# A change to a kernel

A Trainium2 kernel in Tile for eight cores. Each change is traced through the code before it is run; then its result is given, and at the end why.

## The inputs

From the reference program:

~~~python
D_MODEL = 1024
BATCH = 1
SEQ = 1024
DEPTH = 1
N_MIXERS = 2
MLSTM_HEADS = 4
MLSTM_DQK = D_MODEL // (2 * MLSTM_HEADS)
MLSTM_DV = D_MODEL // MLSTM_HEADS
MLSTM_QK = MLSTM_HEADS * MLSTM_DQK
MLSTM_V = MLSTM_HEADS * MLSTM_DV
MLSTM_IN = 2 * MLSTM_QK + 2 * MLSTM_V + 2 * MLSTM_HEADS
CHUNK = 64
SCONV_WIDTH = D_MODEL
CONV_K = 3
D_FF = 2816
EPS = 1e-6
kernel_name = "xlstm_shortconv_convffn_hybrid"
_drawn_inputs = setup_float32
def setup_float32(seed: int = 0) -> dict:
    key = jax.random.key(0)
    ks = jax.random.split(key, 24)
    f32 = jnp.float32
    def nrm(k, shape, scale):
        return jax.random.normal(k, shape, f32) * scale
    def gain(k, shape):
        return 1.0 + 0.02 * jax.random.normal(k, shape, f32)
    b_i = 0.1 * jax.random.normal(ks[3], (MLSTM_HEADS,), f32)
    b_f = 3.0 + 0.5 * jax.random.normal(ks[4], (MLSTM_HEADS,), f32)
    return {
        "x": jax.random.normal(ks[0], (BATCH, SEQ, D_MODEL), f32),
        "l0_norm_mix": gain(ks[1], (D_MODEL,)),
        "l0_mlstm_w_in": nrm(ks[2], (D_MODEL, MLSTM_IN), D_MODEL ** -0.5),
        "l0_mlstm_b_gates": jnp.concatenate([b_i, b_f]),
        "l0_mlstm_head_norm": gain(ks[5], (MLSTM_HEADS, MLSTM_DV)),
        "l0_mlstm_w_out": nrm(ks[6], (MLSTM_V, D_MODEL), MLSTM_V ** -0.5),
        "l0_norm_ffn": gain(ks[7], (D_MODEL,)),
        "l0_ffn_w_up": nrm(ks[8], (D_MODEL, 2 * D_FF), D_MODEL ** -0.5),
        "l0_ffn_conv_w": nrm(ks[9], (CONV_K, 2 * D_FF), CONV_K ** -0.5),
        "l0_ffn_conv_b": nrm(ks[10], (2 * D_FF,), 0.02),
        "l0_ffn_w_down": nrm(ks[11], (D_FF, D_MODEL), D_FF ** -0.5),
        "l1_norm_mix": gain(ks[12], (D_MODEL,)),
        "l1_sconv_w_in": nrm(ks[13], (D_MODEL, 3 * SCONV_WIDTH), D_MODEL ** -0.5),
        "l1_sconv_conv_w": nrm(ks[14], (CONV_K, SCONV_WIDTH), CONV_K ** -0.5),
        "l1_sconv_conv_b": nrm(ks[15], (SCONV_WIDTH,), 0.02),
        "l1_sconv_w_out": nrm(ks[16], (SCONV_WIDTH, D_MODEL), SCONV_WIDTH ** -0.5),
        "l1_norm_ffn": gain(ks[17], (D_MODEL,)),
        "l1_ffn_w_up": nrm(ks[18], (D_MODEL, 2 * D_FF), D_MODEL ** -0.5),
        "l1_ffn_conv_w": nrm(ks[19], (CONV_K, 2 * D_FF), CONV_K ** -0.5),
        "l1_ffn_conv_b": nrm(ks[20], (2 * D_FF,), 0.02),
        "l1_ffn_w_down": nrm(ks[21], (D_FF, D_MODEL), D_FF ** -0.5),
        "final_norm": gain(ks[22], (D_MODEL,)),
    }
def setup_float32(seed=0):
    import zlib
    import numpy as np
    out = dict(_drawn_inputs(seed))
    spreads = {}
    factors = {'l0_mlstm_head_norm': 5.104,
     'l0_norm_ffn': 4.199,
     'l0_ffn_conv_b': 4.31,
     'final_norm': 2.818}
    for name, (base, spread) in spreads.items():
        noise = np.random.default_rng([zlib.crc32(name.encode()), seed]).standard_normal(out[name].shape)
        drawn = base * np.exp(spread * noise) if base else spread * noise
        out[name] = __import__('jax').numpy.asarray(drawn.astype(out[name].dtype))
    for name, factor in factors.items():
        out[name] = (out[name] * factor).astype(out[name].dtype)
    return out
def setup_inputs():
    return {k: jnp.asarray(v).astype(jnp.bfloat16) for k, v in setup_float32(0).items()}
~~~

## The kernel

This version passes the check below. Parts that the changes do not touch are left out, as marked.

~~~python
from concourse import mybir, bass
from concourse.libnrt import PhysicalAddress, get_dma_mask_from_physical, logical_to_physical_core_id
from concourse.masks import make_identity
BF = mybir.dt.bfloat16
F32 = mybir.dt.float32
ALU = mybir.AluOpType
ACT = mybir.ActivationFunctionType
EPS = 1e-6
FF = 2816
Q = FF // 4
def input_shard_spec():
    quarter = ("core_b", "hbm")
    return {"x": (None, "core_a", None), "l0_mlstm_head_norm": (quarter, None)}
def _arms(tc):
    for arm in tc.SwitchCoreId([mybir.EngineType.Pool], n=512):
        lg = arm.logical
        base = lg - lg % 8
        phys = [logical_to_physical_core_id(base + r, arm.node_id_4, trn_type="TRN2") for r in range(8)]
        yield lg % 8, phys
def _send(tc, cc, sem, plan):
    for r, phys in _arms(tc):
        todo = plan(r)
        taken = 0
        transfers = []
        for dst_rank, n_eng, pieces in todo:
            legal = get_dma_mask_from_physical(phys[r], phys[dst_rank]) & ~taken
            engines = [e for e in range(16) if legal >> e & 1][:n_eng]
            assert len(engines) == n_eng
            mask = sum(1 << e for e in engines)
            taken |= mask
            pa = PhysicalAddress.from_phys(phys[dst_rank])
            transfers.append(bass.RemoteDMATransfer(
                dma_engine_mask=mask,
                pieces=[([src], [bass.Dst(dst, rid=pa.rid, pnc=pa.pnc, write_sem=sem.sem)]) for src, dst in pieces],
            ))
        if transfers:
            cc.remote_dma_fused(transfers)
def kernel(tc, ins, outs):
    nc = tc.nc
    out = outs[0]
    x = ins["x"]
    w_in = ins["l0_mlstm_w_in"]
    w_up = ins["l0_ffn_w_up"]
    w_down = ins["l0_ffn_w_down"]
    V, S, G, T, Y = nc.vector, nc.scalar, nc.gpsimd, nc.tensor, nc.sync
    with (
        tc.sbuf_pool(name="const", bufs=1) as cp,
        tc.sbuf_pool(name="work", bufs=2) as wk,
        tc.psum_pool(name="ps", bufs=8) as pp,
    ):
        def ps(name="ps"):
            return pp.tile([128, 512], F32, name=name, tag="ps")
        xr = cp.tile([128, 4, 1024], BF, name="xr", tag="A1")
# ... lines 54 to 68 stand in the diff
        stR = cp.tile([128, 260], BF, name="stR")
        hsR = [cp.tile([128, 4, 2, 64], BF, name=f"hsR{j}") for j in range(2)]
        x2R = [cp.tile([128, 4, 8, 64], BF, name=f"x2R{j}") for j in range(2)]
        haR = cp.tile([128, 16], BF, name="haR")
        acR = [cp.tile([128, 22, 64], BF, name=f"acR{j}") for j in range(2)]
        gaR = [cp.tile([128, 4, 1024], BF, name=f"gaR{j}") for j in range(2)]
        shared = [stR[:], haR[:]] + [t[:] for t in hsR + x2R + acR + gaR]
        idb = cp.tile([128, 128], BF, name="idb")
        make_identity(nc, idb[:])
        idf = cp.tile([128, 128], F32, name="idf")
        make_identity(nc, idf[:])
        onesf = cp.tile([128, 128], F32, name="onesf")
        V.memset(onesf[:], 1.0)
        onesn = cp.tile([128, 128], BF, name="onesn")
        V.memset(onesn[:], 1.0 / 1024.0)
        zrow = cp.tile([128, 512], BF, name="zrow")
        V.memset(zrow[:], 0.0)
        triu = cp.tile([128, 128], F32, name="triu")
        G.affine_select(out=triu[:], in_=onesf[:], pattern=[[1, 128]], compare_op=ALU.is_ge, fill=0.0, base=0, channel_multiplier=-1)
        nflag = cp.tile([128, 8], F32, name="nflag")
# ... lines 89 to 121 stand in the diff
            V.tensor_copy(wup[0:1, lo:lo + 4, 0:769:768], gate.rearrange("p (k c) -> p k c", k=4))
            for k in range(lo, lo + 4):
                Y.dma_start(out=wup[:, k, 0:Q], in_=uv[:, k, bass.ds(hq * Q, Q)])
                Y.dma_start(out=wup[:, k, Q + 64:2 * Q], in_=uv[:, k, bass.ds(hq * Q + FF, 640)])
            if lo == 0:
                Y.dma_start(out=wup[:, :, Q:Q + 64], in_=uv[:, :, bass.ds(hq * Q + (FF + 640), 64)])
        cw = cp.tile([44, 128], BF, name="cw")
        cwd = ins["l0_ffn_conv_w"].rearrange("t (g c) -> t g c", g=2)
        cbd = ins["l0_ffn_conv_b"].rearrange("(g c) -> g c", g=2)
        for g in range(2):
            for t in range(4):
                src = cwd[t, g] if t < 3 else cbd[g]
                Y.dma_start(out=cw[t * 10 + g * 5:t * 10 + g * 5 + 5, :], in_=src[bass.ds(hq * Q, 640)].rearrange("(i c) -> i c", c=128))
            Y.dma_start(out=cw[40:43, g * 64:g * 64 + 64], in_=cwd[:, g, bass.ds(hq * Q + 640, 64)])
            Y.dma_start(out=cw[43:44, g * 64:g * 64 + 64], in_=cbd[g:g + 1, bass.ds(hq * Q + 640, 64)])
        wdn = cp.tile([128, 22, 1024], BF, name="wdn")
        def load_down(hs, gate):
            V.tensor_copy(wdn[0:1, hs[0] * 5:hs[-1] * 5 + 5, 0:1], gate[:, 0:5 * len(hs)].unsqueeze(2))
            for h in hs:
                for i in range(5):
                    Y.dma_start(out=wdn[:, h * 5 + i, :], in_=w_down[h * Q + i * 128:h * Q + i * 128 + 128, :])
                p0 = (h % 2) * 64
                Y.dma_start(out=wdn[p0:p0 + 64, 20 + h // 2, :], in_=w_down[h * Q + 640:h * Q + 704, :])
        with tc.collective(replica_groups=[list(range(8))], shared_outs=shared, sems=16) as cc, tc.manual_schedule():
            sems = list(cc.sems)
            def warm(n):
                wp = ps("wp")
# ... lines 149 to 158 stand in the diff
            st = cp.tile([128, 260], BF, name="st")
            V.memset(st[:, 257:258], 0.0)
            lf = cp.tile([128, 5], F32, name="lf")
            V.memset(lf[:, 4:5], 0.0)
            lfp = cp.tile([128, 5], F32, name="lfp")
            V.memset(lfp[:, 0:1], 0.0)
            ssq = cp.tile([128, 4], F32, name="ssq")
            xg = cp.tile([128, 8, 512], BF, name="xg", tag="A2")
            gz = pp.tile([128, 4, 8], F32, name="gz", tag="ps")
            def blk(a):
                return slice(a * 128, a * 128 + 128)
# ... lines 170 to 175 stand in the diff
                pt = pp.tile([128, 8, 128], BF, name="pt", tag="ps")
                pt3 = pt
                if a == 3:
                    pt3 = pp.tile([128, 8, 128], BF, name="pt", tag="ps")
                for k in range(8):
                    T.transpose((pt if k < 5 else pt3)[:, k, :], xr[:, a, k * 128:(k + 1) * 128], idb[:])
                nv = 8 if a < 3 else 5
                if a == 3:
                    r = cp.tile([128, 4], F32, name="r")
                    rsqrt(r[:], ssq[:], 128)
                V.tensor_tensor(out=xg[:, 0:nv, blk(a)], in0=pt[:, 0:nv], in1=gcol[:, 0:nv].unsqueeze(2).to_broadcast([128, nv, 128]), op=ALU.mult)
                for k in range(nv, 8):
# ... lines 188 to 219 stand in the diff
            nb = cp.tile([128, 5], F32, name="nb")
# ... lines 221 to 235 stand in the diff
            kv_evict(1)
            V.tensor_tensor(out=st[:, 258:260].bitcast(F32), in0=mx[:, 0:1], in1=nb[:, 4:5], op=ALU.subtract)
            ws = cp.tile([128, 4], F32, name="ws")
            S.activation(ws[:], gs[:], ACT.Exp, bias=mx[:, 1:2])
            kw = cp.tile([128, 4, 128], BF, name="kw")
            def weigh(c):
                V.tensor_scalar(out=kw[:, c, :], in0=kr[:, c, :], scalar1=ws[:, c:c + 1], scalar2=None, op0=ALU.mult)
            kv(3, full)
            weigh(0)
            weigh(1)
            kv_evict(2)
            weigh(2)
# ... lines 248 to 253 stand in the diff
                    lo = max(t0, c * 128)
                    n = t0 + 256 - lo
                    dm = cp.tile([128, n], BF, name=f"dm{j}{c}")
                    S.activation(dm[:], mbc[:, lo:lo + n], ACT.Exp, bias=gs[:, c:c + 1], scale=-1.0)
                    if c >= 2 * j:
                        G.affine_select(out=dm[:, 0:128], in_=dm[:, 0:128], pattern=[[1, 128]], compare_op=ALU.is_ge, fill=0.0, base=0, channel_multiplier=-1)
                    dms[j, c] = (dm, lo, n)
            stp = ps("stp")
            kT = cp.tile([128, 512], BF, name="kT")
            pkt = pp.tile([128, 512], BF, name="pkt", tag="ps")
            mcp = ps("mcp")
            mcol = cp.tile([128, 4], F32, name="mcol")
            for c in range(4):
                if c == 3:
                    for a in range(4):
                        T.transpose(pkt[:, blk(a)], kr[:, a, :], idb[:])
                    for a in range(2):
                        T.matmul(mcp[:, a:a + 1], lhsT=mbc[0:1, blk(a)], rhs=onesf[0:1, 0:1], start=True, stop=True)
                T.matmul(stp[:, 0:256], lhsT=kw[:, c, :], rhs=vau[:, c, :], start=(c == 0), stop=(c == 3))
            for c in range(4):
                T.matmul(stp[:, 256:257], lhsT=kw[:, c, :], rhs=onec[:], start=(c == 0), stop=(c == 3))
            for a in range(2, 4):
                T.matmul(mcp[:, a:a + 1], lhsT=mbc[0:1, blk(a)], rhs=onesf[0:1, 0:1], start=True, stop=True)
            S.copy(st[:, 0:257], stp[:, 0:257])
            _send(tc, cc, sems[0], lambda q: [((q + 4) % 8, 8, [(st[:], stR[:])])])
            decay(0)
            load_up(0, st[0:1, 0:8])
            V.tensor_copy(mcol[:], mcp[:, 0:4])
            V.tensor_scalar(out=rq[:, 0:4], in0=r[:], scalar1=float(128 ** -0.5), scalar2=None, op0=ALU.mult)
            V.tensor_scalar(out=rq[:, 4:8], in0=r[:], scalar1=0.5, scalar2=None, op0=ALU.mult)
            qT = cp.tile([128, 512], BF, name="qT")
            def queries(v):
                pq = ps("pq")
# ... lines 287 to 296 stand in the diff
            nqs = {}
            scs = []
# ... lines 299 to 330 stand in the diff
                for c in range(a + 1):
                    p, lo = pT[j, c]
# ... lines 333 to 359 stand in the diff
                V.scalar_tensor_tensor(out=sc[:, 2:4], in0=sc[:, 0:2], scalar=-1.0, in1=em, op0=ALU.mult, op1=ALU.max)
                V.tensor_tensor(out=sc[:, 2:4], in0=sc[:, 0:2], in1=sc[:, 2:4], op=ALU.max)
                V.reciprocal(out=sc[:, 4:6], in_=sc[:, 2:4])
            def mix_den2(j):
                sc = scs[j]
                V.tensor_tensor(out=sc[:, 6:8], in0=sc[:, 4:6], in1=sc[:, 4:6], op=ALU.mult)
                V.tensor_tensor(out=sc[:, 8:10], in0=sc[:, 10:12], in1=sc[:, 6:8], op=ALU.mult)
                V.tensor_scalar(out=sc[:, 8:10], in0=sc[:, 8:10], scalar1=EPS, scalar2=None, op0=ALU.add)
            def mix_pow(j):
                sc = scs[j]
# ... lines 370 to 379 stand in the diff
            def heads(j):
                for u in range(2):
                    tp = pp.tile([128, 2, 128], BF, name="tp", tag="ps")
                    for v in range(2):
                        T.transpose(tp[:, v, :], hgs[j, u][:, v * 128:(v + 1) * 128], idb[:])
                    src = tp[:].rearrange("p v (q t) -> p q v t", q=2)
                    if u == 0:
                        S.copy(hsT[j][:, 0:2], src)
                    else:
                        V.tensor_copy(hsT[j][:, 2:4], src)
                _send(tc, cc, sems[1 + j], lambda q, j=j: [
                    ((q // 4) * 4 + (q + i) % 4, 4, [(hsT[j][:, (q + i) % 4], hsR[j][:, q % 4])]) for i in range(4)])
            x2t = cp.tile([128, 2, 8, 64], F32, name="x2t", tag="A3")
            x2 = [x2t[:, j] for j in range(2)]
            x2nt = cp.tile([128, 2, 8, 64], BF, name="x2nt", tag="A4")
            x2n = [x2nt[:, j] for j in range(2)]
            sqs, xgs, rps, r2s = {}, {}, {}, {}
            xbs = {}
            def out_proj(j, half):
                if half == 0:
                    cc.wait_inc(sems[1 + j], 16, acquire=[hsR[j][:]])
                    sqs[j] = wk.tile([128, 8, 64], BF, name="sq", tag="sq")
                    xgs[j] = wk.tile([128, 8, 64], F32, name="xgf", tag="xgf", bufs=1)
                xb = pp.tile([128, 4, 64], F32, name="xb", tag="ps")
                xbs[j, half] = xb
                d0 = half * 4
                for d in range(4):
                    for k in range(8):
                        T.matmul(xb[:, d, :], lhsT=wout[:, k, (d0 + d) * 128:(d0 + d + 1) * 128], rhs=hsR[j][:, k // 2, k % 2, :], start=(k == 0), stop=(k == 7))
            def out_ev(j, half):
                d0 = half * 4
                dd = slice(d0, d0 + 4)
                xb = xbs[j, half]
                V.tensor_tensor(out=x2[j][:, dd], in0=xb[:], in1=xT[:, j, dd], op=ALU.add)
                S.activation(sqs[j][:, dd], x2[j][:, dd], ACT.Square)
                G.tensor_tensor(out=xgs[j][:, dd], in0=x2[j][:, dd], in1=gcol[:, 8 + d0:12 + d0].unsqueeze(2).to_broadcast([128, 4, 64]), op=ALU.mult)
            r2s = {}
            def ffn_norm1(j):
                rps[j] = ps("rp")
                for d in range(8):
                    T.matmul(rps[j][0:64, 0:1], lhsT=sqs[j][:, d, :], rhs=onesn[:, 0:1], start=(d == 0), stop=(d == 7))
                r2s[j] = wk.tile([64, 1], F32, name="r2", tag="r2")
                rsqrt(r2s[j][:], rps[j][0:64, 0:1], 64)
            def ffn_norm2(j):
                T.matmul(rps[j][:, 64:128], lhsT=r2s[j][:].to_broadcast([64, 128]), rhs=idf[0:64, 0:64], start=True, stop=True)
                V.tensor_tensor(out=x2n[j], in0=xgs[j][:], in1=rps[j][:, 64:128].unsqueeze(1).to_broadcast([128, 8, 64]), op=ALU.mult)
                if j == 1:
                    V.tensor_copy(hal[:], x2n[1][:, :, 62:64])
                    hal2 = hal[:].rearrange("p k t -> p (k t)")
                    _send(tc, cc, sems[5], lambda q: [
                        (4 - (q // 4) * 4 + i, 2, [(hal2, haR[:])]) for i in range(4)] if q % 4 == 3 else [])
                _send(tc, cc, sems[3 + j], lambda q, j=j: [
                    ((q // 4) * 4 + (q + i) % 4, 4, [(x2n[j], x2R[j][:, q % 4])]) for i in range(4)])
            xT = cp.tile([128, 2, 8, 64], BF, name="xT")
            def own_rows(j):
# ... lines 435 to 485 stand in the diff
            mix_den(1)
            out_proj(0, 1)
            out_ev(0, 1)
# ... lines 489 to 501 stand in the diff
            V.tensor_copy(cwf[:, :, 0:10], cpp[:, 0:40].rearrange("p (t i) -> p t i", t=4))
            V.tensor_copy(cwf[:, :, 10:11], cpp[:, 40:44].unsqueeze(2))
            def wtile(k, i):
                c = i * 128 if i < 5 else 640 if i == 10 else 768 + (i - 5) * 128
                return wup[:, k, c:c + 128]
            pS = cp.tile([128, 11, 2 + 512], BF, name="pS", tag="A1")
            act2 = cp.tile([128, 2, 4, 6, 64], BF, name="act2", tag="A2")
            act = [act2[:, j] for j in range(2)]
            order = [0, 5, 1, 6, 2, 7, 3, 8, 4, 9, 10]
            us = {}
            def up(j, i):
                pu = ps("pu")
                for k in range(8):
                    T.matmul(pu[:, 0:256], lhsT=wtile(k, i), rhs=x2R[j][:, :, k, :], start=(k == 0), stop=(k == 7))
                S.copy(pS[:, i, 2 + j * 256:258 + j * 256], pu[:, 0:256])
                u = wk.tile([128, 256], BF, name="u", tag="u", bufs=12)
                S.activation(u[:], pu[:, 0:256], ACT.Identity, scale=cwf[:, 2, i:i + 1], bias=cwf[:, 3, i:i + 1])
                us[j, i] = u
            def glu_silu(j, i, gg, vv, lo):
                sg = wk.tile([128, 256], BF, name="sg", tag="sg", bufs=3)
                S.activation(sg[lo:128, :], gg, ACT.Silu)
                E = V if j == 1 and i == 4 else G
                E.tensor_tensor(out=act[j][lo:128, :, i, :], in0=sg[lo:128, :].rearrange("p (q t) -> p q t", q=4), in1=vv.rearrange("p (q t) -> p q t", q=4), op=ALU.mult)
            def conv(j, i):
                u = us[j, i]
                lo = 2 - 2 * j
                o = j * 256 + lo
                n = 256 - lo
                for t in (1, 0):
                    V.scalar_tensor_tensor(out=u[:, lo:256], in0=pS[:, i, o + t:o + t + n], scalar=cwf[:, t, i:i + 1], in1=u[:, lo:256], op0=ALU.mult, op1=ALU.add)
                return u
            def conv_head():
                hd = cp.tile([128, 11, 2], F32, name="hd")
                hu = cp.tile([128, 11, 2], F32, name="hu")
                def tap(t):
                    return cwf[:, t, :].unsqueeze(2).to_broadcast([128, 11, 2])
                V.tensor_tensor(out=hd[:], in0=pS[:, :, 2:4], in1=tap(2), op=ALU.mult)
                V.tensor_tensor(out=hd[:], in0=hd[:], in1=tap(3), op=ALU.add)
                for t in range(2):
                    V.tensor_tensor(out=hu[:], in0=pS[:, :, t:t + 2], in1=tap(t), op=ALU.mult)
                    V.tensor_tensor(out=hd[:], in0=hd[:], in1=hu[:], op=ALU.add)
                hs = cp.tile([128, 6, 2], F32, name="hsg")
                S.activation(hs[:, 0:5, :], hd[:, 0:5, :], ACT.Silu)
                S.activation(hs[64:128, 5, :], hd[0:64, 10, :], ACT.Silu)
                return hd, hs
            def head_glu(hd, hs):
                V.tensor_tensor(out=act[0][:, 0, 0:5, 0:2], in0=hs[:, 0:5, :], in1=hd[:, 5:10, :], op=ALU.mult)
                V.tensor_tensor(out=act[0][64:128, 0, 5, 0:2], in0=hs[64:128, 5, :], in1=hd[64:128, 10, :], op=ALU.mult)
            def glu(j, i):
                if i < 5:
                    ug, uv2, lo = conv(j, i), conv(j, 5 + i), 0
                    gg, vv = ug[:], uv2[:]
                else:
                    um, lo = conv(j, 10), 64
                    gg, vv = um[0:64, :], um[64:128, :]
                return gg, vv, lo
            def exch(j):
                def plan(q):
                    h = q % 4
                    p0 = (h % 2) * 64
                    todo = []
                    for i in range(4):
                        d = (h + i) % 4
                        todo.append(((q // 4) * 4 + d, 4, [
                            (act[j][:, d, 0:5, :], acR[j][:, h * 5:h * 5 + 5, :]),
                            (act[j][64:128, d, 5, :], acR[j][p0:p0 + 64, 20 + h // 2, :]),
                        ]))
# ... lines 569 to 579 left out
            for step in range(6):
                for u, i in enumerate(order[2 * step + 2:2 * step + 4]):
                    up(0, i)
                    if step == 0:
                        (ffn_norm1, ffn_norm2)[u](1)
# ... lines 585 to 589 left out
                if step == 2:
                    cc.wait_inc(sems[5], 2, acquire=[haR[:]])
                    haz = cp.tile([128, 8, 2], BF, name="haz")
                    V.tensor_scalar(out=haz[:].rearrange("p k t -> p (k t)"), in0=haR[:], scalar1=flag[:], scalar2=None, op0=ALU.mult)
            php = pp.tile([128, 11, 2], F32, name="php", tag="ps")
            for i in range(11):
                for k in range(8):
                    T.matmul(php[:, i, :], lhsT=wtile(k, i), rhs=haz[:, k, :], start=(k == 0), stop=(k == 7))
# ... lines 598 to 620 left out
            def down(j, ds):
                yb = ps("yb")
                w = len(ds)
                yv = yb[:, 0:w * 64].rearrange("p (d t) -> p d t", d=w)
                for u, d in enumerate(ds):
                    for k in range(22):
                        T.matmul(yv[:, u, :], lhsT=wdn[:, k, d * 128:(d + 1) * 128], rhs=acR[j][:, k, :], start=(k == 0), stop=(k == 21))
                dd = slice(ds[0], ds[0] + w)
                V.tensor_tensor(out=x3[j][:, dd], in0=yv, in1=x2[j][:, dd], op=ALU.add)
                S.activation(sq3[j][:, dd], x3[j][:, dd], ACT.Square)
                V.tensor_tensor(out=x3g[j][:, dd], in0=x3[j][:, dd], in1=gcol[:, 16 + ds[0]:16 + ds[0] + w].unsqueeze(2).to_broadcast([128, w, 64]), op=ALU.mult)
            def finish(j):
                rp = ps("rp")
                for d in range(8):
                    T.matmul(rp[0:64, 0:1], lhsT=sq3[j][:, d, :], rhs=onesn[:, 0:1], start=(d == 0), stop=(d == 7))
                r3 = wk.tile([64, 1], F32, name="r3", tag="r3")
                rsqrt(r3[:], rp[0:64, 0:1], 64)
                xts = [pp.tile([64, 512], BF, name="xt", tag="ps") for _ in range(2)]
                for d in range(8):
                    T.transpose(xts[d // 4][:, (d % 4) * 128:(d % 4) * 128 + 128], x3g[j][:, d, :], idb[:])
                fo = wk.tile([64, 1024], BF, name="fo", tag="fo", bufs=1)
                S.activation(fo[:, 0:512], xts[0][:], ACT.Copy, scale=r3[:])
                V.tensor_scalar(out=fo[:, 512:1024], in0=xts[1][:], scalar1=r3[:], scalar2=None, op0=ALU.mult)
                for q, phys in _arms(tc):
# ... lines 645 to 649 left out
                    cc.remote_dma_fused([bass.RemoteDMATransfer(dma_engine_mask=mask, srcs=[fo[:]], dsts=[
                        bass.Dst(gaR[j][p0:p0 + 64, q % 4, :], rid=pa.rid, pnc=pa.pnc, write_sem=sems[8 + 2 * j + q // 4].sem)])])
# ... lines 652 to 654 left out
                for half in range(2):
                    for lo in (0, 2):
                        t0 = half * 512 + j * 256 + lo * 64
                        Y.dma_start(out=out[0, t0:t0 + 128, :].rearrange("(q t) d -> t q d", q=2), in_=gaR[j][half * 64:half * 64 + 64, lo:lo + 2])
# ... lines 659 to 668 left out
~~~

## The check

Each version is built for the chip and then run in the instruction-level simulator with its race detector on. The run must end, and the outputs must be finite and agree with the reference within bounds. A version can fail by a data race, a semaphore race, a deadlock, NaN or inf, wrong values, a read of memory that it has not written, or a refusal by the build. The simulator fills memory that was never written with NaN and refuses most reads of bytes that still belong to an earlier tile. Tile gives a tile its slot at its first write; tiles of one tag take their slots in the order in which the code first writes them, while other ready work may be reordered; a deadlock over slots is found when the kernel is built. The race detector takes semaphore waits and drains, with what follows from them, as order. Queue order serves between TensorE's matmuls and transposes, except in the row-tile case below; on another engine it does not order a compute instruction's write after an earlier compute instruction's read, whatever the distance. It also counts as data races, when nothing orders them, two engines on one PSUM bank and 32-partition quadrant, reads included; two matmuls from different row tiles of one tiling mode into one bank and quadrant; and two Pool instructions in which different Q7 cores both read or both write the same 16 partitions, the cores being counted from each operand's start partition. A wait on an engine's compute instruction covers its earlier compute instructions. Most reads of SBUF or PSUM bytes last written under another tensor's name are refused, padding included.

## Change 1, to the kernel above

~~~diff
--- before.py
+++ after.py
@@ -54,15 +54,17 @@
         nhalf = cp.tile([128, 4], F32, name="nhalf")
         V.memset(nhalf[:], -0.5)
         rq = cp.tile([128, 8], F32, name="rq")
+        grw = cp.tile([8, 128], BF, name="grw")
+        S.dma_start(out=grw[:], in_=ins["l0_norm_mix"].rearrange("(k p) -> k p", p=128))
         S.activation(rq[0:1, 0:1], nhalf[0:1, 0:1], ACT.Softplus)
-        grw = cp.tile([24, 128], BF, name="grw")
-        S.dma_start(out=grw[0:8, :], in_=ins["l0_norm_mix"].rearrange("(k p) -> k p", p=128))
-        S.dma_start(out=grw[8:16, :], in_=ins["l0_norm_ffn"].rearrange("(k p) -> k p", p=128))
-        S.dma_start(out=grw[16:24, :], in_=ins["final_norm"].rearrange("(k p) -> k p", p=128))
         for a in range(4):
             Y.dma_start(out=xr[:, a, :], in_=x[0, a * 128:(a + 1) * 128, :])
-        pid = nc.partition_id()
-        hq = pid % 4
+        wv = w_in.rearrange("(k p) c -> p k c", p=128)
+        wg = cp.tile([128, 8, 8], BF, name="wg")
+        Y.dma_start(out=wg[:], in_=wv[:, :, 3072:3080])
+        hq = nc.sync.partition_id() % 4
+        pidv = nc.vector.partition_id()
+        hv = pidv % 4
         def rsqrt(dst, src, n):
             V.tensor_scalar(out=dst, in0=src, scalar1=EPS, scalar2=None, op0=ALU.add)
             G.tensor_tensor(out=dst, in0=dst, in1=nhalf[0:n, 0:dst.shape[1]], op=ALU.pow)
@@ -89,33 +91,33 @@
         V.memset(nflag[:, 0:4], 0.0)
         V.memset(nflag[:, 4:8], 1.0)
         flag = cp.tile([128, 1], F32, name="flag")
-        V.tensor_copy(flag[:], nflag[:, bass.ds(pid, 1)])
+        V.tensor_copy(flag[:], nflag[:, bass.ds(pidv, 1)])
         for g in gaR:
             G.memset(g[:], 0.0)
-        wv = w_in.rearrange("(k p) c -> p k c", p=128)
-        wg = cp.tile([128, 8, 8], BF, name="wg")
-        S.dma_start(out=wg[:], in_=wv[:, :, 3072:3080])
-        bgb = cp.tile([128, 8], BF, name="bgb")
-        S.dma_start(out=bgb[:], in_=ins["l0_mlstm_b_gates"][:].partition_broadcast(128))
-        hnb = cp.tile([128, 256], BF, name="hnb")
-        S.dma_start(out=hnb[:], in_=ins["l0_mlstm_head_norm"][0].partition_broadcast(128))
         wkv = cp.tile([128, 8, 384], BF, name="wkv", tag="A3")
         for lo in (0, 4):
             k = slice(lo, lo + 4)
             Y.dma_start(out=wkv[:, k, 0:128], in_=wv[:, k, bass.ds(hq * 128 + 512, 128)])
             Y.dma_start(out=wkv[:, k, 128:384], in_=wv[:, k, bass.ds(hq * 256 + 1024, 256)])
+        bgb = cp.tile([128, 8], BF, name="bgb")
+        Y.dma_start(out=bgb[:], in_=ins["l0_mlstm_b_gates"][:].partition_broadcast(128))
         wq = cp.tile([128, 8, 128], BF, name="wq", tag="A6")
         Y.dma_start(out=wq[:], in_=wv[:, :, bass.ds(hq * 128, 128)])
         wo = cp.tile([128, 8, 256], BF, name="wo", tag="A5")
         for lo in (0, 4):
             k = slice(lo, lo + 4)
             Y.dma_start(out=wo[:, k, :], in_=wv[:, k, bass.ds(hq * 256 + 2048, 256)])
+        hnb = cp.tile([128, 256], BF, name="hnb")
+        Y.dma_start(out=hnb[:], in_=ins["l0_mlstm_head_norm"][0].partition_broadcast(128))
         xo = cp.tile([64, 2, 1024], BF, name="xo")
         for j in range(2):
             Y.dma_start(out=xo[:, j, :], in_=x[0, bass.ds(hq * 64 + j * 256, 64), :])
         wout = cp.tile([128, 8, 1024], BF, name="wout")
         for k in range(8):
             Y.dma_start(out=wout[:, k, :], in_=ins["l0_mlstm_w_out"][k * 128:(k + 1) * 128, :])
+        grf = cp.tile([16, 128], BF, name="grf")
+        Y.dma_start(out=grf[0:8, :], in_=ins["l0_norm_ffn"].rearrange("(k p) -> k p", p=128))
+        Y.dma_start(out=grf[8:16, :], in_=ins["final_norm"].rearrange("(k p) -> k p", p=128))
         wup = cp.tile([128, 8, 2 * Q], BF, name="wup")
         uv = w_up.rearrange("(k p) c -> p k c", p=128)
         def load_up(lo, gate):
@@ -149,10 +151,10 @@
                 for _ in range(n):
                     T.matmul(wp[:], lhsT=zrow[:, 0:128], rhs=zrow[:], start=True, stop=True)
             warm(8)
-            gps = pp.tile([128, 24], BF, name="gps", tag="ps")
-            T.transpose(gps[:], grw[:], idb[0:24, 0:24])
+            gps = pp.tile([128, 8], BF, name="gps", tag="ps")
+            T.transpose(gps[:], grw[:], idb[0:8, 0:8])
             gcol = cp.tile([128, 24], F32, name="gcol")
-            V.tensor_copy(gcol[:], gps[:])
+            V.tensor_copy(gcol[:, 0:8], gps[:])
             hn5 = cp.tile([128, 256], BF, name="hn5")
             onec = cp.tile([128, 1], BF, name="onec")
             V.memset(onec[:], 1.0)
@@ -170,6 +172,17 @@
             def gate_proj(a):
                 for k in range(8):
                     T.matmul(gz[:, a, :], lhsT=xg[:, k, blk(a)], rhs=wg[:, k, :], start=(k == 0), stop=(k == 7))
+            vau = cp.tile([128, 4, 256], BF, name="vau")
+            kr = cp.tile([128, 4, 128], BF, name="kr")
+            pks = {}
+            def kv(a, ks):
+                if a not in pks:
+                    pks[a] = ps("pk")
+                for k in ks:
+                    T.matmul(pks[a][:, 0:384], lhsT=xg[:, k, blk(a)], rhs=wkv[:, k, :], start=(k == 0), stop=(k == 7))
+            def kv_evict(a):
+                V.tensor_scalar(out=kr[:, a, :], in0=pks[a][:, 0:128], scalar1=r[:, a:a + 1], scalar2=None, op0=ALU.mult)
+                S.activation(vau[:, a, :], pks[a][:, 128:384], ACT.Copy, scale=r[:, a:a + 1])
             for a in range(4):
                 junk = wk.tile([128, 1024], BF, name="junk", tag="junk", bufs=1)
                 S.activation(junk[:], xr[:, a, :], ACT.Square, scale=1.0 / 32.0, accum_out=ssq[:, a:a + 1])
@@ -188,32 +201,23 @@
                     S.activation(xg[:, k, blk(a)], pt3[:, k, :], ACT.Copy, scale=gcol[:, k:k + 1])
                 if a:
                     gate_proj(a - 1)
-                    if a > 1:
-                        warm(3)
+                if a > 1:
+                    kv(0, range(4 * a - 8, 4 * a - 4))
             gate_proj(3)
-            vau = cp.tile([128, 4, 256], BF, name="vau")
-            kr = cp.tile([128, 4, 128], BF, name="kr")
-            pks = {}
-            def kv(a, ks):
-                if a not in pks:
-                    pks[a] = ps("pk")
-                for k in ks:
-                    T.matmul(pks[a][:, 0:384], lhsT=xg[:, k, blk(a)], rhs=wkv[:, k, :], start=(k == 0), stop=(k == 7))
-            def kv_evict(a):
-                V.tensor_scalar(out=kr[:, a, :], in0=pks[a][:, 0:128], scalar1=r[:, a:a + 1], scalar2=None, op0=ALU.mult)
-                S.activation(vau[:, a, :], pks[a][:, 128:384], ACT.Copy, scale=r[:, a:a + 1])
             full = range(8)
             bgf = cp.tile([128, 8], F32, name="bgf")
             V.tensor_copy(bgf[:], bgb[:])
-            V.tensor_scalar(out=hn5[:], in0=hnb[:], scalar1=0.5, scalar2=None, op0=ALU.mult)
             zb = cp.tile([128, 4, 8], F32, name="zb")
             V.tensor_tensor(out=zb[:], in0=gz[:], in1=r[:].unsqueeze(2).to_broadcast([128, 4, 8]), op=ALU.mult)
-            V.tensor_tensor(out=zb[:], in0=zb[:], in1=bgf[:].unsqueeze(1).to_broadcast([128, 4, 8]), op=ALU.add)
-            li = zb[:, :, bass.ds(hq, 1)]
-            S.activation(lf[:, 0:4].unsqueeze(2), zb[:, :, bass.ds(hq + 4, 1)], ACT.Softplus, scale=-1.0)
+            z2 = cp.tile([128, 4, 2], F32, name="z2")
+            V.tensor_tensor(
+                out=z2[:].unsqueeze(3), in0=zb[:].rearrange("p a (g h) -> p a g h", g=2)[:, :, :, bass.ds(hv, 1)],
+                in1=bgf[:].rearrange("p (g h) -> p g h", g=2)[:, :, bass.ds(hv, 1)].unsqueeze(1).to_broadcast([128, 4, 2, 1]), op=ALU.add)
+            li = z2[:, :, 0:1]
+            S.activation(lf[:, 0:4].unsqueeze(2), z2[:, :, 1:2], ACT.Softplus, scale=-1.0)
             S.activation(rq[0:1, 0:1], nhalf[0:1, 0:1], ACT.Exp)
             V.tensor_tensor_scan(out=lfp[:, 1:5], data0=zrow[:, 0:4], data1=lf[:, 0:4], initial=0.0, op0=ALU.add, op1=ALU.add)
-            kv(0, full)
+            kv(1, full)
             bps = ps("bps")
             T.matmul(bps[:, 0:5], lhsT=triu[:], rhs=lf[:], start=True, stop=False)
             T.matmul(bps[:, 0:5], lhsT=onesf[:], rhs=lfp[:], start=False, stop=True)
@@ -221,15 +225,14 @@
             V.tensor_copy(nb[:], bps[:, 0:5])
             gs = cp.tile([128, 4], F32, name="gs")
             V.tensor_tensor(out=gs[:].unsqueeze(2), in0=li, in1=nb[:, 0:4].unsqueeze(2), op=ALU.add)
-            kv(1, range(0, 4))
+            kv(2, range(0, 3))
             gbc = ps("gbc")
             for c in range(4):
                 T.matmul(gbc[:, blk(c)], lhsT=gs[:, c:c + 1].to_broadcast([128, 128]), rhs=idf[:], start=True, stop=True)
-            kv(1, range(4, 8))
+            kv(2, range(3, 8))
             kv_evict(0)
             mbc = cp.tile([128, 512], F32, name="mbc", tag="A4")
             V.tensor_tensor_scan(out=mbc[:], data0=zrow[:], data1=gbc[:], initial=-3.0e38, op0=ALU.add, op1=ALU.max)
-            kv(2, full)
             mx = cp.tile([128, 2], F32, name="mx")
             V.tensor_scalar(out=mx[:, 0:1], in0=mbc[:, 511:512], scalar1=0.0, scalar2=None, op0=ALU.max)
             V.tensor_scalar(out=mx[:, 1:2], in0=mx[:, 0:1], scalar1=-1.0, scalar2=None, op0=ALU.mult)
@@ -248,6 +251,14 @@
             kv_evict(3)
             weigh(3)
             dms = {}
+            def decay1(c):
+                lo = max(256, c * 128)
+                n = 512 - lo
+                dm = cp.tile([128, n], BF, name=f"dm1{c}")
+                S.activation(dm[:], mbc[:, lo:lo + n], ACT.Exp, bias=gs[:, c:c + 1], scale=-1.0)
+                if c >= 2:
+                    G.affine_select(out=dm[:, 0:128], in_=dm[:, 0:128], pattern=[[1, 128]], compare_op=ALU.is_ge, fill=0.0, base=0, channel_multiplier=-1)
+                dms[1, c] = (dm, lo, n)
             def decay(j):
                 t0 = j * 256
                 for c in range(2 * j + 2):
@@ -287,10 +298,9 @@
                 h2 = slice(v * 256, v * 256 + 256)
                 for k in range(8):
                     T.matmul(pq[:, 0:256], lhsT=wq[:, k, :], rhs=xg[:, k, h2], start=(k == 0), stop=(k == 7))
-                V.tensor_copy(qT[:, h2], pq[:, 0:256])
-            queries(0)
+                return lambda: V.tensor_copy(qT[:, h2], pq[:, 0:256])
             S.copy(kT[:], pkt[:])
-            decay(1)
+            V.tensor_scalar(out=hn5[:], in0=hnb[:], scalar1=0.5, scalar2=None, op0=ALU.mult)
             hsT = [cp.tile([128, 4, 2, 64], BF, name=f"hsT{j}") for j in range(2)]
             og = cp.tile([128, 4, 256], BF, name="og")
             pT = {}
@@ -299,32 +309,39 @@
             for j in range(2):
                 scs.append(cp.tile([128, 16], F32, name=f"sc{j}"))
             sps = {}
-            def scores(j, part=None):
+            def scores(j):
                 for c in range(2 * j + 2):
                     dm, lo, n = dms[j, c]
-                    if part != 1:
-                        sps[j, c] = ps("sp")
-                        T.matmul(sps[j, c][:, 0:n], lhsT=kT[:, blk(c)], rhs=qT[:, lo:lo + n], start=True, stop=True)
-                    if part is None or (part == 0) == (c < 1):
-                        p = cp.tile([128, n], BF, name=f"pT{j}{c}")
-                        V.tensor_tensor(out=p[:], in0=sps[j, c][:, 0:n], in1=dm[:], op=ALU.mult)
-                        pT[j, c] = (p, lo)
+                    if c % 2 == 0:
+                        sp2 = ps("sp")
+                    sps[j, c] = sp2[:, (c % 2) * 256:(c % 2) * 256 + n]
+                    T.matmul(sps[j, c], lhsT=kT[:, blk(c)], rhs=qT[:, lo:lo + n], start=True, stop=True)
+            def scores_ev(j, c):
+                dm, lo, n = dms[j, c]
+                p = cp.tile([128, n], BF, name=f"pT{j}{c}")
+                V.tensor_tensor(out=p[:], in0=sps[j, c], in1=dm[:], op=ALU.mult)
+                pT[j, c] = (p, lo)
             ths = {}
             def ogate(a):
                 po = ps("po")
                 for k in range(8):
                     T.matmul(po[:, 0:256], lhsT=xg[:, k, blk(a)], rhs=wo[:, k, :], start=(k == 0), stop=(k == 7))
-                th = wk.tile([128, 256], BF, name="th", tag="th", bufs=4)
-                S.activation(th[:], po[:, 0:256], ACT.Tanh, scale=rq[:, 4 + a:5 + a])
-                ths[a] = th
+                def ev():
+                    th = wk.tile([128, 256], BF, name="th", tag="th", bufs=4)
+                    S.activation(th[:], po[:, 0:256], ACT.Tanh, scale=rq[:, 4 + a:5 + a])
+                    ths[a] = th
+                return ev
             def ogate_ev(a):
                 V.scalar_tensor_tensor(out=og[:, a, :], in0=ths[a][:], scalar=1.0, in1=hn5[:], op0=ALU.add, op1=ALU.mult)
             dns = {}
+            def nq_new(a):
+                if a % 2 == 0:
+                    dns[a // 2] = pp.tile([128, 4], F32, name="dn", tag="ps")
+                nqs[a] = ps("nq")
             def intra(a):
                 j, u = a // 2, a % 2
-                if u == 0:
-                    dns[j] = pp.tile([128, 4], F32, name="dn", tag="ps")
-                nqs[a] = ps("nq")
+                if a not in nqs:
+                    nq_new(a)
                 for c in range(a + 1):
                     p, lo = pT[j, c]
                     T.matmul(nqs[a][:, 0:256], lhsT=p[:, a * 128 - lo:a * 128 - lo + 128], rhs=vau[:, c, :], start=(c == 0), stop=(c == a))
@@ -333,27 +350,28 @@
                     T.matmul(dns[j][:, u:u + 1], lhsT=p[:, a * 128 - lo:a * 128 - lo + 128], rhs=onec[:], start=(c == 0), stop=(c == a))
             def inter(a):
                 j, u = a // 2, a % 2
+                if a not in nqs:
+                    nq_new(a)
                 T.matmul(nqs[a][:, 256:512], lhsT=qT[:, blk(a)], rhs=cin[:, 0:256], start=True, stop=True)
                 T.matmul(dns[j][:, 2 + u:3 + u], lhsT=qT[:, blk(a)], rhs=cin[:, 256:257], start=True, stop=True)
             hh = {}
-            def mix(j):
+            tms = {}
+            def mix_tm(a):
+                tms[a] = wk.tile([128, 256], F32, name="tm", tag="tm")
+                S.activation(tms[a][:], nqs[a][:, 256:512], ACT.Copy, scale=ab[:, 4 + a:5 + a])
+            def mix_h(a):
+                sc = scs[a // 2]
+                u = a % 2
+                hh[a] = wk.tile([128, 256], F32, name="hs", tag="hs", bufs=4)
+                V.scalar_tensor_tensor(out=hh[a][:], in0=nqs[a][:, 0:256], scalar=ab[:, a:a + 1], in1=tms[a][:], op0=ALU.mult, op1=ALU.add)
+                jk = wk.tile([128, 256], BF, name="jk", tag="jk")
+                S.activation(jk[:], hh[a][:], ACT.Square, scale=1.0 / 16.0, accum_out=sc[:, 10 + u:11 + u])
+            def mix_dn(j):
                 sc = scs[j]
                 al, be = ab[:, 2 * j:2 * j + 2], ab[:, 4 + 2 * j:6 + 2 * j]
-                tms = []
-                for u in range(2):
-                    a = 2 * j + u
-                    tm = wk.tile([128, 256], F32, name="tm", tag="tm")
-                    S.activation(tm[:], nqs[a][:, 256:512], ACT.Copy, scale=ab[:, 4 + a:5 + a])
-                    tms.append(tm)
                 V.tensor_tensor(out=sc[:, 0:2], in0=dns[j][:, 0:2], in1=al, op=ALU.mult)
                 V.tensor_tensor(out=sc[:, 2:4], in0=dns[j][:, 2:4], in1=be, op=ALU.mult)
                 V.tensor_tensor(out=sc[:, 0:2], in0=sc[:, 0:2], in1=sc[:, 2:4], op=ALU.add)
-                for u in range(2):
-                    a = 2 * j + u
-                    hh[a] = wk.tile([128, 256], F32, name="hs", tag="hs", bufs=4)
-                    V.scalar_tensor_tensor(out=hh[a][:], in0=nqs[a][:, 0:256], scalar=ab[:, a:a + 1], in1=tms[u][:], op0=ALU.mult, op1=ALU.add)
-                    jk = wk.tile([128, 256], BF, name="jk", tag="jk")
-                    S.activation(jk[:], hh[a][:], ACT.Square, scale=1.0 / 16.0, accum_out=sc[:, 10 + u:11 + u])
             def mix_den(j):
                 sc = scs[j]
                 em = ea[:, 8 + 2 * j:10 + 2 * j]
@@ -370,10 +388,11 @@
                 G.tensor_tensor(out=sc[:, 12:14], in0=sc[:, 8:10], in1=nhalf[:, 0:2], op=ALU.pow)
             tps = {}
             hgs = {}
+            def gated_sc(j):
+                sc = scs[j]
+                V.tensor_tensor(out=sc[:, 14:16], in0=sc[:, 12:14], in1=sc[:, 4:6], op=ALU.mult)
             def gated(j, u):
                 sc = scs[j]
-                if u == 0:
-                    V.tensor_tensor(out=sc[:, 14:16], in0=sc[:, 12:14], in1=sc[:, 4:6], op=ALU.mult)
                 hg = wk.tile([128, 256], BF, name="hg", tag="hg")
                 V.scalar_tensor_tensor(out=hg[:], in0=hh[2 * j + u][:], scalar=sc[:, 14 + u:15 + u], in1=og[:, 2 * j + u, :], op0=ALU.mult, op1=ALU.mult)
                 hgs[j, u] = hg
@@ -435,51 +454,80 @@
                 xp = pp.tile([128, 8, 64], BF, name="xp", tag="ps")
                 for k in range(8):
                     T.transpose(xp[:, k, :], xo[:, j, k * 128:(k + 1) * 128], idb[0:64, 0:64])
-                S.copy(xT[:, j], xp[:])
-            own_rows(0)
+                return lambda: S.copy(xT[:, j], xp[:])
+            qe0 = queries(0)
+            qe0()
+            po0 = ogate(0)
             scores(0)
+            for c in range(2):
+                decay1(c)
+            po0()
+            for c in range(2, 4):
+                decay1(c)
+            scores_ev(0, 0)
+            po1 = ogate(1)
             intra(0)
-            intra(1)
             cc.wait_inc(sems[0], 8, acquire=[stR[:]])
             cin = cp.tile([128, 257], BF, name="cin")
             m_in = cp.tile([128, 1], F32, name="m_in")
             mt = cp.tile([128, 4], F32, name="mt")
             ea = cp.tile([128, 12], F32, name="ea")
+            scores_ev(0, 1)
             V.tensor_tensor(out=m_in[:], in0=stR[:, 258:260].bitcast(F32), in1=flag[:], op=ALU.mult)
-            V.tensor_scalar(out=cin[:], in0=stR[:, 0:257], scalar1=flag[:], scalar2=None, op0=ALU.mult)
             V.tensor_scalar(out=mt[:], in0=mcol[:], scalar1=m_in[:], scalar2=None, op0=ALU.max)
             V.tensor_tensor(out=ea[:, 0:4], in0=mcol[:], in1=mt[:], op=ALU.subtract)
             V.tensor_scalar(out=ea[:, 4:8], in0=mt[:], scalar1=-1.0, scalar2=m_in[:], op0=ALU.mult, op1=ALU.add)
             V.scalar_tensor_tensor(out=ea[:, 8:12], in0=mt[:], scalar=-1.0, in1=nb[:, 0:4], op0=ALU.mult, op1=ALU.add)
+            V.tensor_scalar(out=cin[:], in0=stR[:, 0:257], scalar1=flag[:], scalar2=None, op0=ALU.mult)
             S.activation(ea[:], ea[:], ACT.Exp)
+            po1()
             ab = cp.tile([128, 8], F32, name="ab")
             V.tensor_tensor(out=ab[:].rearrange("p (u c) -> p u c", u=2), in0=ea[:, 0:8].rearrange("p (u c) -> p u c", u=2), in1=rq[:, 0:4].unsqueeze(1).to_broadcast([128, 2, 4]), op=ALU.mult)
+            intra(1)
             inter(0)
             inter(1)
-            mix(0)
-            ogate(0)
-            ogate(1)
-            queries(1)
+            mix_tm(0)
+            mix_tm(1)
+            qe1 = queries(1)
+            xe0 = own_rows(0)
+            po2 = ogate(2)
+            ogate_ev(0)
+            mix_h(0)
+            mix_h(1)
+            mix_dn(0)
             mix_den(0)
+            xe0()
+            S.activation(rq[0:1, 0:1], nhalf[0:1, 0:1], ACT.Silu)
+            qe1()
             mix_den2(0)
             mix_pow(0)
-            ogate_ev(0)
             ogate_ev(1)
-            scores(1, 0)
+            gated_sc(0)
             gated(0, 0)
             gated(0, 1)
-            ogate(2)
+            scores(1)
+            inter(2)
+            inter(3)
             heads(0)
-            S.activation(rq[0:1, 0:1], nhalf[0:1, 0:1], ACT.Silu)
-            ogate(3)
             load_up(4, hsT[0][0:1, 0, 0, 0:8])
-            scores(1, 1)
+            po2()
+            po3 = ogate(3)
+            xe1 = own_rows(1)
+            po3()
+            mix_tm(2)
+            mix_tm(3)
+            xe1()
+            for c in range(4):
+                scores_ev(1, c)
             intra(2)
             intra(3)
-            inter(2)
-            inter(3)
-            mix(1)
-            own_rows(1)
+            ogate_ev(2)
+            mix_h(2)
+            mix_h(3)
+            mix_dn(1)
+            gps2 = pp.tile([128, 16], BF, name="gps2", tag="ps")
+            T.transpose(gps2[:], grf[:], idb[0:16, 0:16])
+            V.tensor_copy(gcol[:, 8:24], gps2[:])
             hal = cp.tile([128, 8, 2], BF, name="hal")
             out_proj(0, 0)
             out_ev(0, 0)
@@ -489,13 +537,12 @@
             mix_den2(1)
             ffn_norm1(0)
             mix_pow(1)
-            ogate_ev(2)
             ogate_ev(3)
+            ffn_norm2(0)
+            gated_sc(1)
             gated(1, 0)
-            ffn_norm2(0)
             gated(1, 1)
             heads(1)
-            warm(6)
             cpp = pp.tile([128, 44], BF, name="cpp", tag="ps")
             T.transpose(cpp[:], cw[:], idb[0:44, 0:44])
             cwf = cp.tile([128, 4, 11], F32, name="cwf")
~~~

### Trace

1. Hunks in order.
- Head: `grw` shrinks to [8,128]; `wv` and `wg` move up with the load on `Y`; `pid` becomes `pidv` on Vector, `hq` a sync value, `hv` new.
- Loads: `flag` indexes by `pidv`; `bgb`, `hnb` go to `Y`; `grf` [16,128] is new.
- `gps` shrinks to 8 columns, `gcol[:, 0:8]` only.
- `kv`, `kv_evict`, `vau`, `kr` are defined earlier; `kv(0, ...)` replaces `warm(3)`.
- Gates: `z2` replaces the in-place `zb` add; kv pieces shift.
- `decay1(c)` is added.
- `queries`, `ogate`, `own_rows` return their evictions; `scores` puts two blocks in one `sp` bank; `mix` splits into `mix_tm`, `mix_h`, `mix_dn`.
- Main order is rewritten; `gps2` fills `gcol[:, 8:24]`; `warm(6)` goes.

2. Does a name survive that is no longer defined? `pid` had its printed uses in `hq` and `flag`, and both are replaced. `hq` is now a sync value; its printed uses are `wkv`, `wq`, `wo`, `xo`, `load_up`, `cw`, all on `Y`. The gate selection, formerly `bass.ds(hq, 1)` on Vector and Scalar, now uses `hv` on Vector alone, and Scalar reads the static `z2[:, :, 1:2]`. Left-out lines cannot be checked for `pid`.

3. Is `z2` right? `zb` is [128,4,8], and `(g h)` with g=2 gives h=4. Column g*4+hv is input gate hv for g=0 and forget gate hv for g=1, matching `concatenate([b_i, b_f])`. On core 6, hv=2: columns 2 and 6, the old `hq` and `hq + 4`. `in1` is [128,2,1], unsqueezed to [128,1,2,1] and broadcast to [128,4,2,1]; the output is [128,4,2,1]. Three free dims fit Vector's 3-D patterns. Every element of `z2` is written. `li` is [128,4,1], the shape that the `gs` add takes.

4. Does any reader see `gcol` columns 8 to 23 before `gps2`? Early readers are `gcol[:, 0:nv]` and `gcol[:, k:k+1]`, k at most 7. `out_ev(0, 0)` reads `gcol[:, 8 + d0:12 + d0]`, and stands after `V.tensor_copy(gcol[:, 8:24], gps2[:])`. Rows 0..7 of `grf` hold `l0_norm_ffn`, giving columns 8..15; rows 8..15 hold `final_norm`, giving 16..23, as `down` indexes. The transpose takes K=16 with `idb[0:16, 0:16]`, bf16 into bf16, an even count.

5. The kv pieces. At a=2, `range(0, 4)`; at a=3, `range(4, 8)`: block 0 gets k 0..7 once. All of `xg[:, :, blk(0)]` was written at a=0. `kv(2)` runs 0..2 and then 3..7. Interleaved matmuls go to `gz` and `gbc`, other banks, so no `start` clears an open group. `r` is set at a=3, before `kv_evict(0)`.

6. PSUM slots, first half. First writes: wp, gps, pt0, pt1, gz, pt2, pk0, pt3 make eight. The second a=3 tile takes wp's slot, whose matmuls have ended. pk1, bps, pk2, gbc take gps, pt0, pt1, pt2, all with readers printed earlier. pk3 comes after the eviction of pk0 and pk1. Does a reader wait behind an allocation? `gz` is read by the `zb` multiply before `kv(1, full)`. No cycle.

7. Slots, second half, counting tiles whose last reader is still ahead. stp, pkt, mcp end with `S.copy(st...)`, `S.copy(kT...)` and the `mcol` copy: 0. pq0 in and out; po0 1; spA 2; `po0()` 1; po1 2; nq0 and dn0 4; `scores_ev(0, 1)` 3; `po1()` 2; nq1 3; pq1 4; xp0 5; po2 6. Then `mix_h(0)`, `mix_h(1)`, `mix_dn(0)`, `xe0()`, `qe1()` leave 1.
- `scores(1)`: spB, spC make 3. `inter(2)` makes nq2 and dn1: 5; `inter(3)` makes nq3: 6. `heads(0)`: tp0 7, tp1 at most 8.
- `po2()` 5, po3 6, xp1 7, `po3()` 6, `xe1()` 5, four `scores_ev` 3, and `mix_h(2)`, `mix_h(3)`, `mix_dn(1)` 0.

The peak is 8 even with tp0 still counted, so the pool never asks for a ninth.

8. Do the shared `sp` banks break values? c=0 has n=256 in columns 0..255; c=1 has n=128 (j=0) or 256 (j=1) from column 256; for j=1, c=2 has 256 in a new bank and c=3 has 128. All fit in 512. Each is a single matmul with `start` and `stop`. The PSUM page says `first_mm` clears bits, not data, over the bank, so the first block survives the second. `scores_ev` reads on Vector the same tile; Tile orders same-bank accesses of one tensor.

9. The reversed order for a=2,3: `inter` writes `nqs[2][:, 256:512]` and `dns[1][:, 2:3]` complete, then `intra(2)` opens columns 0..255 with `start=(c == 0)`. Again only bits clear, and no group is open. In `dn1`, column 0 accumulates over c 0..2 and then column 1 over c 0..3, in sequence. `mix_tm(2)` reads nq2 on Scalar before `intra(2)` writes that bank: the tile's bank tracking makes TensorE wait, and Scalar's work before it (`po2()`, `po3()`) needs only earlier matmuls.

10. `nq_new` for a=3: `dns[1]` was made at a=2. For a=0, `intra(0)` makes both; `inter(0)` finds them. `intra(0)` reads only `pT[0, 0]`, made by `scores_ev(0, 0)`; `intra(1)` needs `pT[0, 1]`, made before it.

11. `decay1`: c=0..3 give lo 256, 256, 256, 384 and n 256, 256, 256, 128, equal to `decay(1)`. The mask applies for c at least 2. All four stand before `scores(1)`, and `mbc` (tag A4) has its last reader here, before `x2nt` is written.

12. Work tags. `tm` has two slots: `mix_tm(2)` needs slot 0, last read by `mix_h(0)`, earlier. `th` four, `hs` four, `jk` two, `hg` two: `gated(1, 0)` follows `heads(0)`. No cycle.

13. `rq`: the dummy `ACT.Silu` writes `rq[0:1, 0:1]` after `ab` has read it; `po2()` and `po3()` scale by `rq[:, 6:7]` and `rq[:, 7:8]`, untouched. `hn5` is now computed just after the `kT` copy, before `ogate_ev(0)`. `xT[:, 0]` comes from `xe0()` and `xT[:, 1]` from `xe1()`, both before `out_ev`.

14. Semaphores: `sems[0]` still gets 8 from the peer. Sends keep the order st, heads(0), x2n 0, heads(1). The wait on `sems[0]` stands after this core's own send, and `decay1`'s Pool masks precede it, so no ring forms.

15. Space: `grf` adds 256 bytes and `z2` 32 per partition. The total cannot be formed, since the `x3` tiles are left out.

16. Weighing: no fault followed. The riskiest new access is `intra(2)` starting a group in the bank where `inter(2)` left its result; the clear-bits-not-data rule and bank tracking close it. The peak of eight slots is the other tight place, and it holds. Residual doubt lies in the SBUF total and unseen uses of `pid`. The forecast is a pass.

Verdict before the run: it passes the check (chance of passing: 84 in 100).

### Result

The version passed the check.

## Why change 1 passed

A near version deadlocked:

~~~text
concourse.bass_interp.DeadlockException: Deadlock detected!
Tile nq_1117 (needed by I-1118, InstMatmult from kernel.py::353) is waiting for a slot of tag 'ps' of pool 'ps' (bufs=8); all of that tag's slots are held by dn_1113, nq_1114, po_1069, sp_1105, sp_1107, sp_1109, sp_1111, xp_1060.
If the tiles on a line above must be live at the same time, raise bufs= for their tag or give some of them another tag.
Core 0, ins I-1119, InstMatmult from kernel.py::354 deadlocked waiting for instruction I-1118, InstMatmult from kernel.py::353 to start in instruction I-1119
[cut]
~~~

From that version to this one:

~~~diff
--- before.py
+++ after.py
@@ -313,10 +313,12 @@
                 for c in range(2 * j + 2):
                     dm, lo, n = dms[j, c]
-                    sps[j, c] = ps("sp")
-                    T.matmul(sps[j, c][:, 0:n], lhsT=kT[:, blk(c)], rhs=qT[:, lo:lo + n], start=True, stop=True)
+                    if c % 2 == 0:
+                        sp2 = ps("sp")
+                    sps[j, c] = sp2[:, (c % 2) * 256:(c % 2) * 256 + n]
+                    T.matmul(sps[j, c], lhsT=kT[:, blk(c)], rhs=qT[:, lo:lo + n], start=True, stop=True)
             def scores_ev(j, c):
                 dm, lo, n = dms[j, c]
                 p = cp.tile([128, n], BF, name=f"pT{j}{c}")
-                V.tensor_tensor(out=p[:], in0=sps[j, c][:, 0:n], in1=dm[:], op=ALU.mult)
+                V.tensor_tensor(out=p[:], in0=sps[j, c], in1=dm[:], op=ALU.mult)
                 pT[j, c] = (p, lo)
             ths = {}
@@ -489,5 +491,4 @@
             qe1 = queries(1)
             xe0 = own_rows(0)
-            xe1 = own_rows(1)
             po2 = ogate(2)
             ogate_ev(0)
@@ -496,4 +497,5 @@
             mix_dn(0)
             mix_den(0)
+            xe0()
             S.activation(rq[0:1, 0:1], nhalf[0:1, 0:1], ACT.Silu)
             qe1()
@@ -507,9 +509,9 @@
             inter(2)
             inter(3)
-            xe0()
             heads(0)
             load_up(4, hsT[0][0:1, 0, 0, 0:8])
             po2()
             po3 = ogate(3)
+            xe1 = own_rows(1)
             po3()
             mix_tm(2)
~~~

The tight place is the eight-slot tag `ps` around `scores(1)`, `inter(2)`, `inter(3)` and `heads(0)`. When TensorE reaches `heads(0)`, six slots are held: po2, two `sp`, `dn`, two `nq`. The two `tp` tiles make eight. `S.copy(hsT[j][:, 0:2], src)` and `V.tensor_copy(hsT[j][:, 2:4], src)` release them without needing later TensorE work, so `po3` can follow.

The near version gave each score block its own `ps("sp")`, four for `scores(1)`, and ran `own_rows(1)` before `ogate(2)`. Its message lists exactly that: four `sp`, one `po`, one `xp`, `dn` and one `nq`, with a second `nq` waiting in the matmul of `inter`. Likely the `xp` is that of `own_rows(1)`, because Scalar could run `xe0()` freely. The cycle follows from the printed order: `po2()` stands behind the Scalar copy in `heads(0)`, and `scores_ev(1, c)` behind its Vector copy. Both copies need transposes that TensorE issues after `inter(3)`.

`if c % 2 == 0:` halves the score tiles, and `xe1 = own_rows(1)` after `po3` removes another holder. The message gives half of the deciding rule, that all slots of the tag are held; the printed order gives the other half, that each holder's release lies behind the waiter. The two blocks sharing a bank keep their values because, by the PSUM page, `first_mm` clears bits and not data.

On a chip. No chip run of this version is shown, and a pass in the simulator leaves that open.

The trace in hindsight. The forecast was right. Step 7 decided it: its count of 1 left before `scores(1)`, then 3, 5, 6 and at most 8, recounts correctly. Its closing words are false: "the pool never asks for a ninth". TensorE can reach `po3` while po2, two `sp`, `dn`, two `nq` and two `tp` are held; what saves it is that the `tp` copies on Scalar and Vector wait for no later matmul. Steps 8 and 9 rightly closed the shared bank and the reversed group order. Step 16 ranked the bank reuse above the slots, though the near run failed on slots. The result settles the SBUF doubt of step 15 and the unseen uses of `pid` in step 2, both of which rested on left-out lines.

To carry over. When evictions are deferred past later matmuls, count the live PSUM tiles at each first write and check that, when all `bufs` slots are held, some holder's release does not stand, on its own engine's queue, behind work that needs the waiting matmul.
